# Two-layer network with attention, convolution, delta-rule memory and product-key experts

A Trainium2 kernel in raw Bass, and a series of changes to it. Each change is traced through the code, then its result is given.

The sync queue loads constants, activations and a stream of weight tiles into four `raw` slots. GpSimd splits each weight tile into a high part `wH` and a rest `wL`, two slots each, and the tensor engine multiplies them with split activations into two alternating PSUM banks. The scalar and vector engines empty those banks and, with further matmuls of the tensor engine, do the norms, attention, stick-breaking, delta-rule and expert-selection work between the products. Named semaphores order each producer and consumer: `Chain` waits after every vector instruction it wraps, `Side.wait` and `Side.at` wait for a count, and `Side.signal` only attaches an increment. At the ends of phases `meet` drains the tensor, scalar and vector engines and makes each wait for the other two.

## The inputs

The reference program's inputs, by name, type and shape:

~~~text
x: float32 [1, 512, 1024]
mem: float32 [1, 256, 1024]
positions: int32 [1, 512]
norm_mix_g: float32 [1, 1024]
w_in: float32 [1, 1024, 2560]
lam_q1: float32 [1, 64]
lam_k1: float32 [1, 64]
lam_q2: float32 [1, 64]
lam_k2: float32 [1, 64]
subln_g: float32 [1, 128]
cv_dw_w: float32 [1, 31, 512]
cv_dw_b: float32 [1, 512]
cv_ln_g: float32 [1, 512]
cv_ln_b: float32 [1, 512]
w_out: float32 [1, 1024, 1024]
norm_cross_g: float32 [1, 1024]
norm_mem_g: float32 [1, 1024]
w_cq: float32 [1, 1024, 1024]
w_ckv: float32 [1, 1024, 2048]
w_co: float32 [1, 1024, 1024]
norm_ffn_g: float32 [1, 1024]
w_up: float32 [1, 1024, 5632]
ffn_dw_w: float32 [1, 3, 5632]
w_down: float32 [1, 2816, 1024]
norm_final_g: float32 [1024]
mix_norm_w_2: float32 [1, 1024]
w_in_2: float32 [1, 1024, 9232]
sb_q_norm_w_2: float32 [1, 128]
sb_k_norm_w_2: float32 [1, 128]
gdn_conv_w_2: float32 [1, 4, 3072]
gdn_a_log_2: float32 [1, 8]
gdn_dt_bias_2: float32 [1, 8]
gdn_out_norm_w_2: float32 [1, 128]
w_branch_sb_2: float32 [1, 1024, 1024]
w_branch_gdn_2: float32 [1, 1024, 1024]
w_out_2: float32 [1, 1024, 1024]
ffn_norm_w_2: float32 [1, 1024]
peer_w_q_2: float32 [1, 1024, 2048]
peer_keys1_2: float32 [1, 8, 128, 128]
peer_keys2_2: float32 [1, 8, 128, 128]
peer_u_2: float32 [1, 16384, 1024]
peer_v_2: float32 [1, 16384, 1024]
~~~

## The kernel

This version passes the check below. Parts that the changes do not touch are left out, as marked.

~~~python
import math
from contextlib import ExitStack
import numpy as np
import concourse.bass as bass
from concourse import mybir
P = 128
F32 = mybir.dt.float32
F32R = mybir.dt.float32r
U32 = mybir.dt.uint32
I32 = mybir.dt.int32
ALU = mybir.AluOpType
ACT = mybir.ActivationFunctionType
AX = mybir.AxisListType.X
D = 1024
S = 512
KB = D // P
TB = S // P
NMEM = 256
MB = NMEM // P
EPS = 1e-6
TAPS = 31
FFB = 2816 // P
NH2 = 8
GROUPS = 16
TG = S // 32
NEG = -1e30
CONSTS = {}
# ... lines 28 to 32 left out
N_CONST = _at
PARAMS = {}
# ... lines 35 to 41 left out
N_PARAM = _at
TILE = {}
# ... lines 44 to 49 left out
N_TILES = _at
# ... lines 51 to 53 left out
    def put(name, a):
        o, n = CONSTS[name]
        c[:, o:o + n] = a
# ... lines 57 to 83 left out
    def __init__(self, eng, sem):
        self.eng, self.sem, self.n = eng, sem, 0
    def __call__(self, ins):
        ins.then_inc(self.sem, 1)
        self.n = self.n + 1
        self.eng.wait_ge(self.sem, self.n)
class Side:
    def __init__(self, eng, sems, barrier_name, others):
        self.eng, self.sems = eng, sems
        self.n = {}
        self.phase, self.me, self.others = 0, barrier_name, others
    def wait(self, name, k=1):
        self.n[name] = self.n.get(name, 0) + k
        self.eng.wait_ge(self.sems(name), self.n[name])
    def at(self, name, value):
        if value > 0:
            self.eng.wait_ge(self.sems(name), value)
    def made(self, name):
        k = self.n.get("made " + name, 0)
        self.n["made " + name] = k + 1
        return k
    def signal(self, ins, name):
        ins.then_inc(self.sems(name), 1)
    def meet(self):
        self.phase += 1
        self.eng.drain().then_inc(self.sems(self.me), 1)
        for o in self.others:
            self.eng.wait_ge(self.sems(o), self.phase)
def build(nc, a, first=True, second=True):
    with ExitStack() as ctx:
        sem_of = {}
        def sems(name):
            if name not in sem_of:
                sem_of[name] = ctx.enter_context(nc.semaphore(name))
            return sem_of[name]
        def sb(name, shape, dt=F32, on=None):
            return (on or ctx).enter_context(nc.sbuf_tensor("sb_" + name, shape, dt))
        ps = [ctx.enter_context(nc.psum_tensor(f"bank{i}", [P, 512], F32)) for i in range(8)]
        cst = sb("consts", [P, N_CONST])
        par = sb("params", [P, N_PARAM])
        xT = sb("xT", [P, KB, S])
        hH = sb("hH", [P, KB, S], F32R)
        hL = sb("hL", [P, KB, S], F32R)
        raw = sb("raw", [P, 4, D])
        wH = sb("wH", [P, 2, D], F32R)
        wL = sb("wL", [P, 2, D], F32R)
        sq = sb("sq", [P, 4, S])
        tmp = sb("tmp", [P, 4, S])
        dg = sb("dg", [P, 2, S])
        st = sb("st", [P, 5, 64])
        def C(name, i=0, n=None):
            o, w = CONSTS[name]
            return cst[:, o + i:o + i + (n or w)]
        def PM(name, i=0, n=1):
            return par[:, PARAMS[name][0] + i:PARAMS[name][0] + i + n]
        ss = sb("ss", [P, 2, 16])
        cell = sb("cell", [P, 2])
        sc = sb("sc", [P, 16])
        def over(spec, inner=()):
            with ExitStack() as e:
                got = {n: sb(n, s, d, on=e) for n, s, d in spec}
                for more in inner:
                    got.update(more())
            return got
        B = {}
        B.update(over([("kmem", [P, 8, NMEM], F32), ("vmem", [P, MB, D], F32)], (
            lambda: over([("memT", [P, 8, NMEM], F32)]),
            lambda: over([("qkT", [P, 8, S], F32), ("vT", [P, 4, S], F32), ("vtok", [P, TB, S], F32),
                          ("cpad", [P, 4, S + 32], F32), ("cacc", [P, 4, S], F32), ("cos", [P, S], F32),
                          ("sin", [P, S], F32), ("pos", [P, S], I32), ("p", [P, 2, 2, S], F32),
                          ("att", [P, 2, S], F32), ("attT", [P, 2, S], F32), ("oT", [P, 4, S], F32)]),
            lambda: over([("qx", [P, 8, S], F32), ("px", [P, 2, NMEM], F32), ("pxT", [P, 2, MB, S], F32)]))))
        B.update(over([("zH", [P, FFB, S], F32R), ("zL", [P, FFB, S], F32R), ("uab", [P, 2, 2, S + 2], F32)]))
        B.update(over([("merged", [P, 8, S], F32)], (
            lambda: over([("sbq", [P, 8, S], F32)], (
                lambda: over([("sbk", [P, 8, S], F32), ("sbv", [P, 8, S], F32), ("sbvt", [P, TB, D], F32),
                              ("tz", [P, 1280], F32), ("ls", [P, 1280], F32), ("Lp", [P, 1280], F32)]),
                lambda: over([("oH", [P, 8, S], F32R), ("oL", [P, 8, S], F32R)]))),
            lambda: over([("gq", [P, 8, S], F32)], (
                lambda: over([("gk", [P, 8, S], F32), ("gv", [P, 8, S], F32)], (
                    lambda: over([("gpad", [P, 4, S + 4], F32)]),
                    lambda: over([("kw", [P, 4, P], F32), ("vb", [P, 4, P], F32), ("er", [P, 4, P], F32),
                              ("dT", [P, 4, P], F32), ("LT", [P, 4, P], F32), ("aT", [P, 4, P], F32),
                              ("Tm", [P, 4, P], F32), ("Rm", [P, 4, P], F32), ("Xm", [P, 4, P], F32),
# ... lines 168 to 182 left out
        W = a["weights"]
        Wl = W[0:n_loop].rearrange("(j s) p f -> j s p f", s=4)
        ident, ones = C("ident"), C("ones")
        def freed(t):
            past = min(max(t - TILE["down"], 0), 22)
            return t // 2 - past // 2
        def tile_ready(E, t, j=None, per=0):
            E.eng.wait_ge(sems(f"tile_done{t % 2}"), t // 2 + 1 if j is None else t // 2 + 1 + per * j)
        def emptied(E, t, j=None, per=0):
            v = freed(t) + 1
            E.eng.wait_ge(sems(f"bank_free{t % 2}"), v if j is None else v + per * j)
        def empties(ins, t):
            ins.then_inc(sems(f"bank_free{t % 2}"), 1)
        def bank(t, w=S):
            return ps[t % 2][:, 0:w]
        def norm_act(E, groups, nk, src, nt=TB, split=False, **_):
            w = nt * P
            for g in range(groups):
# ... lines 201 to 211 left out
        def norm_pe(E, groups, nk, src, nt=TB, **_):
            w = nt * P
            E.at("var_ready", E.made("norm"))
            for g in range(groups):
                for k in range(nk):
                    E.wait("sq_ready")
                    i = E.made("sq")
                    for t in range(nt):
                        o = g * nt + t
                        mm = nc.tensor.matmul(ps[2][:, o:o + 1], sq[:, i % 4, t * P:(t + 1) * P], ones[:, 0:1],
                                              start=(g == 0 and k == 0 and t == 0), stop=True,
                                              skip_group_check=True)
                    E.signal(mm, "sq_used")
            for g in range(groups):
# ... lines 226 to 228 left out
                E.signal(nc.tensor.matmul(ps[3 + i % 2][:, 0:w], ones, dg[:, i % 2, 0:w],
                                          start=True, stop=True), "rb_ready")
        def norm_dve(E, chain, groups, nk, src, gain, scale, nt=TB, split=None, dst=None):
            w = nt * P
            m = groups * nt
            v = nc.vector
            E.wait("sq_used", groups * nk)
            E.signal(v.tensor_scalar(st[:, 0, 0:m], ps[2][:, 0:m], scale, EPS, ALU.mult, ALU.add), "var_ready")
            E.wait("std_ready")
            chain(v.reciprocal(st[:, 2, 0:m], st[:, 1, 0:m]))
            chain(v.tensor_tensor(st[:, 3, 0:m], st[:, 2, 0:m], st[:, 2, 0:m], ALU.mult))
            chain(v.tensor_tensor(st[:, 3, 0:m], st[:, 3, 0:m], st[:, 0, 0:m], ALU.mult))
            chain(v.tensor_scalar(st[:, 3, 0:m], st[:, 3, 0:m], -0.5, 1.5, ALU.mult, ALU.add))
            chain(v.tensor_tensor(st[:, 4, 0:m], st[:, 2, 0:m], st[:, 3, 0:m], ALU.mult))
            def diagonal(g):
                i = E.made("diag")
                E.at("rb_ready", i - 1)
                E.signal(v.tensor_tensor(dg[:, i % 2, 0:w].rearrange("p (a b) -> p a b", b=P),
                                         ident.unsqueeze(1).to_broadcast([P, nt, P]),
                                         st[:, 4, g * nt:(g + 1) * nt].unsqueeze(2).to_broadcast([P, nt, P]),
                                         ALU.mult), "diag_ready")
# ... lines 250 to 277 left out
        def hi_part(E, H, w=S):
            E.wait("v_ready")
            i = E.made("v")
            E.signal(nc.scalar.activation(H, tmp[:, i % 4, 0:w], ACT.Copy), "hi_ready")
        def lo_part(E, what, w=S, name="lo_ready"):
            i, (H, L) = what
            E.wait("hi_ready")
            E.signal(nc.vector.tensor_tensor(L, tmp[:, i % 4, 0:w], H.bitcast(F32), ALU.subtract), name)
        HS = lambda g, k: (hH[:, k, :], hL[:, k, :])
        X = lambda g, k: xT[:, k, :]
        def main_norm(name):
            return dict(groups=1, nk=KB, src=X, gain=lambda g, k: PM(name, k), scale=1.0 / D, split=HS)
        NORMS = {
# ... lines 291 to 298 left out
            "ln": dict(groups=1, nk=4, src=lambda g, k: B["cacc"][:, k, :], gain=lambda g, k: PM("ln_g", k),
                       scale=1.0 / 512, dst=lambda g, k: B["cacc"][:, k, :]),
            "sb": dict(groups=16, nk=1, src=lambda g, k: B["sbq" if g < 8 else "sbk"][:, g % 8, :],
                       gain=lambda g, k: sc[:, 5:6] if g < 8 else PM("sbk"), scale=1.0 / P,
                       dst=lambda g, k: B["sbq" if g < 8 else "sbk"][:, g % 8, :]),
# ... lines 304 to 310 left out
        act = nc.scalar
        offs = [0, 512, 896, 1152]
        qw = [S - P * kb for kb in range(TB)]
        def second_pe(E, products, one_tile, turn, h_hi, h_lo):
            pe = E.eng
            norm_pe(E, **NORMS["mix2"])
            E.meet()
            products("sb_qkv", 24, h_hi, h_lo)
            for b in range(8):
                emptied(E, TILE["sb_qkv"] + 16 + b)
                E.at("sbv_turned", b - 1)
                for t in range(TB):
                    mm = turn(ps[5 + b % 2][:, t * P:(t + 1) * P], B["sbv"][:, b, t * P:(t + 1) * P])
                E.signal(mm, "sbv_turn")
            E.meet()
            norm_pe(E, **NORMS["sb"])
            E.meet()
            for h in range(NH2):
                for kb in range(TB):
                    E.at("sb_L", TB * h)
                    if kb == 0:
                        E.at("sb_o_copied", h)
                    E.signal(nc.tensor.matmul(ps[4 + kb][:, 0:qw[kb]], B["sbk"][:, h, kb * P:(kb + 1) * P],
                                              B["sbq"][:, h, kb * P:S], start=True, stop=True), "sb_z")
                for kb in reversed(range(TB)):
                    E.wait("sb_L")
                    E.at("sb_la", TB * h)
                    mm = nc.tensor.matmul(ps[kb][:, 0:qw[kb]], C("low"), B["Lp"][:, offs[kb]:offs[kb] + qw[kb]],
                                          start=True, stop=True)
                    for later in range(kb + 1, TB):
                        mm = nc.tensor.matmul(ps[kb][:, P * (later - kb):qw[kb]], ones,
                                              B["Lp"][:, offs[later]:offs[later] + qw[later]],
                                              start=False, stop=True, skip_group_check=True)
                    E.signal(mm, "sb_S")
                for kb in range(TB):
                    E.at("sb_am", TB * h + TB)
                    mm = nc.tensor.matmul(ps[4][:, P * kb:S], B["sbvt"][:, kb, h * P:(h + 1) * P],
                                          B["tz"][:, offs[kb]:offs[kb] + qw[kb]], start=(kb == 0), stop=True,
                                          skip_group_check=True)
                E.signal(mm, "sb_o")
            E.meet()
            E.meet()
            products("gate_sb", 8, h_hi, h_lo)
            products("branch_sb", 8, lambda k: B["oH"][:, k, :], lambda k: B["oL"][:, k, :])
            E.meet()
            products("gdn_qkv", 24, h_hi, h_lo)
            products("ba", 1, h_hi, h_lo)
            E.meet()
            norm_pe(E, **NORMS["l2"])
            for t in range(TB):
                mm = turn(ps[5][:, t * P:(t + 1) * P], tmp[:, 0, t * P:(t + 1) * P])
            E.signal(mm, "ba_turned")
            E.wait("g_ready")
            pe.matmul(ps[6][:, 0:32], C("upi"), B["ga"][:, 1], start=True, stop=True)
            E.signal(pe.matmul(ps[6][:, 32:64], ones, B["ga"][:, 1], start=True, stop=True), "g_sums")
            E.meet()
            for n in range(2 * TB):
                tb, h0 = n // 2, 4 * (n % 2)
                ts = slice(tb * P, (tb + 1) * P)
                col = lambda x: slice(x * P, (x + 1) * P)
                E.at("gd_end", n)
                for x in range(4):
                    turn(ps[0][:, col(x)], B["gk"][:, h0 + x, ts])
                for x in range(4):
                    mm = turn(ps[1][:, col(x)], B["gv"][:, h0 + x, ts])
                E.signal(mm, "gd_turned")
                for x in range(4):
                    pe.matmul(ps[2][:, col(x)], B["gk"][:, h0 + x, ts], B["gk"][:, h0 + x, ts], start=True, stop=True)
                for x in range(4):
                    mm = pe.matmul(ps[3][:, col(x)], B["gk"][:, h0 + x, ts], B["gq"][:, h0 + x, ts], start=True, stop=True)
                E.signal(mm, "gd_kk")
                E.wait("gd_diag")
                E.signal(pe.matmul(ps[4][:, :], ones, dg[:, 0, :], start=True, stop=True), "gd_rows")
                E.wait("gd_diag")
                E.signal(pe.matmul(ps[5][:, :], ones, dg[:, 1, :], start=True, stop=True), "gd_rows")
                for lv in range(7):
                    E.wait("gd_N")
                    for x in range(4):
                        mm = pe.matmul(ps[6][:, col(x)], B["Nm"][:, x], B["Tm"][:, x], start=True, stop=True)
                    E.signal(mm, "gd_X")
                    E.wait("gd_Xc")
                    for x in range(4):
                        mm = pe.matmul(ps[7][:, col(x)], B["Rm"][:, x], B["Xm"][:, x], start=True, stop=True)
                    E.signal(mm, "gd_Y")
                    for x in range(4):
                        mm = pe.matmul(ps[6][:, col(x)], B["Xm"][:, x], B["Rm"][:, x], start=True, stop=True)
                    E.signal(mm, "gd_Y")
                for x in range(4):
                    mm = pe.matmul(ps[2][:, col(x)], B["gk"][:, h0 + x, ts], B["state"][:, h0 + x], start=True, stop=True)
                E.signal(mm, "gd_kS")
                E.wait("gd_rhs")
                for x in range(4):
                    mm = pe.matmul(ps[3][:, col(x)], B["Rm"][:, x], B["rhs"][:, x], start=True, stop=True)
                E.signal(mm, "gd_v")
                E.wait("gd_vc")
                for x in range(4):
                    pe.matmul(ps[4][:, col(x)], B["state"][:, h0 + x], B["er"][:, x], start=True, stop=False)
                    mm = pe.matmul(ps[4][:, col(x)], B["Xm"][:, x], B["aT"][:, x], start=False, stop=True)
                E.signal(mm, "gd_o")
                for x in range(4):
                    mm = pe.matmul(ps[5][:, col(x)], B["kw"][:, x], B["Xm"][:, x], start=True, stop=True)
                E.signal(mm, "gd_S")
            E.meet()
# ... lines 414 to 428 left out
            for u in range(32):
                tb, h = u // 8, u % 8
                E.at("tk_read", 2 * (u - 1))
                for c in range(2):
                    mm = pe.matmul(ps[2 + u % 2][:, c * P:(c + 1) * P], B["qp"][:, 2 * h + c, tb * P:(tb + 1) * P],
                                   B["keys"][:, 2 * h + c, :], start=True, stop=True)
                E.signal(mm, "tk_scores")
                if h == 7:
                    for c in range(3):
                        E.wait("tk_expert")
                        E.at("slots_copied", 3 * tb + c)
                        E.signal(turn(ps[4][:, 0:P], B["eg"][:, c]), "slots_turned")
            E.meet()
            with pe.Fori(0, TG) as j:
                for r in range(8):
                    pe.wait_ge(sems("gb_rows"), 8 * j + (r + 1))
                    pe.wait_ge(sems("gb_copied"), 8 * j + max(r - 1, 0))
                    for x in range(4):
                        mm = pe.matmul(ps[2 + r % 2][:, x * P:(x + 1) * P], B["gated"][:, r % 2, x], B["onehot"][:, r % 2, x],
                                       start=True, stop=True)
                    mm.then_inc(sems("gb_product"), 1)
            E.meet()
# ... lines 451 to 455 left out
                    def weighed(k):
                        if d == 0:
                            pe.wait_ge(sems("pz_ready"), 8 * j + (k + 1))
                    one_tile(t0 + 8 + d, lambda k: B["pzH"][:, k, :], lambda k: B["pzL"][:, k, :], S, j, 16, ready=weighed)
            E.meet()
        def second_act(E, eng, copy_tiles):
# ... lines 462 to 467 left out
            E.meet()
            norm_act(E, **NORMS["sb"])
            E.meet()
            for h in range(NH2):
                for kb in range(TB):
                    E.wait("sb_z")
                    E.at("sb_o", h)
                    E.signal(act.activation(B["tz"][:, offs[kb]:offs[kb] + qw[kb]], ps[4 + kb][:, 0:qw[kb]], ACT.Abs), "sb_step")
                E.wait("sb_step", 4)
                E.signal(act.activation(B["tz"][:], B["tz"][:], ACT.Exp, scale=-1.0), "sb_step")
                E.wait("sb_step")
                E.signal(act.activation(B["tz"][:], B["tz"][:], ACT.Ln, bias=1.0), "sb_t")
                for kb in reversed(range(TB)):
                    E.wait("sb_la")
                    E.at("sb_L", TB * h + TB)
                    o = slice(offs[kb], offs[kb] + qw[kb])
                    E.signal(act.activation(B["tz"][:, o], B["ls"][:, o], ACT.Exp), "sb_a")
                E.wait("sb_o")
                E.signal(act.activation(B["sbq"][:, h, :], ps[4][:, :], ACT.Copy), "sb_o_copied")
# ... lines 487 to 593 left out
        def second_dve(E, eng, chain, add_tiles):
# ... lines 595 to 606 left out
            for h in range(NH2):
                E.wait("sb_t")
                for kb in reversed(range(TB)):
                    o = slice(offs[kb], offs[kb] + qw[kb])
                    z = ps[4 + kb][:, 0:qw[kb]]
                    E.at("sb_a", TB * h)
                    chain(v.scalar_tensor_tensor(out=B["ls"][:, o], in0=z, scalar=0.0, in1=B["tz"][:, o], op0=ALU.min, op1=ALU.subtract))
                    E.at("sb_S", TB * h)
                    chain(v.scalar_tensor_tensor(out=B["Lp"][:, o], in0=z, scalar=0.0, in1=B["tz"][:, o], op0=ALU.max, op1=ALU.add))
                    d = slice(offs[kb], offs[kb] + P)
                    E.signal(v.tensor_tensor(B["Lp"][:, d], B["Lp"][:, d], C("ups"), ALU.mult), "sb_L")
                for kb in reversed(range(TB)):
                    o = slice(offs[kb], offs[kb] + qw[kb])
                    E.wait("sb_S")
                    E.signal(v.tensor_tensor(B["ls"][:, o], B["ls"][:, o], ps[kb][:, 0:qw[kb]], ALU.subtract), "sb_la")
                for kb in reversed(range(TB)):
                    d = slice(offs[kb], offs[kb] + P)
                    E.wait("sb_a")
                    E.signal(v.tensor_tensor(B["tz"][:, d], B["tz"][:, d], C("ups"), ALU.mult), "sb_am")
            E.meet()
            for h in range(NH2):
# ... lines 628 to 637 left out
            for i in range(24):
# ... lines 639 to 643 left out
                for k in range(1, 4):
                    ins = v.scalar_tensor_tensor(out=to, in0=u[:, k:S + k], scalar=w(k), in1=to, op0=ALU.mult, op1=ALU.add)
                    if k < 3:
                        chain(ins)
# ... lines 648 to 653 left out
            chain(v.tensor_copy(ga(8), bt[:, :, 0:8]))
            E.signal(v.tensor_tensor(ga(9), bt[:, :, 8:16], PM("dt", 0, 8).unsqueeze(1).to_broadcast([P, TB, 8]), ALU.add), "ba_raw")
            E.wait("ga_act", 2)
            E.at("ba_raw", 1)
            chain(v.scalar_tensor_tensor(out=ga(9), in0=ga(9), scalar=0.0, in1=ga(2), op0=ALU.max, op1=ALU.add))
            E.signal(v.scalar_tensor_tensor(out=ga(1), in0=ga(9), scalar=-1.0, in1=sc[:, 8:16].unsqueeze(1).to_broadcast([P, TB, 8]),
                                            op0=ALU.mult, op1=ALU.mult), "g_ready")
# ... lines 661 to 670 left out
            for n in range(2 * TB):
                tb, h0 = n // 2, 4 * (n % 2)
                ts = slice(tb * P, (tb + 1) * P)
                gs = lambda m: B["ga"][:, m, tb, h0:h0 + 4].unsqueeze(2).to_broadcast(bc)
                bank4 = lambda m: ps[m][:, :].rearrange("p (x t) -> p x t", x=4)
                d4 = lambda m: dg[:, m, :].rearrange("p (x t) -> p x t", x=4)
# ... lines 677 to 704 left out
                chain(v.tensor_tensor(B["rhs"][:], bank4(2), gs(8), ALU.mult))
                E.signal(v.tensor_tensor(B["rhs"][:], B["rhs"][:], B["vb"][:], ALU.add), "gd_rhs")
                E.wait("gd_o")
                chain(v.tensor_copy(B["gq"][:, h0:h0 + 4, ts], bank4(4)))
                E.wait("gd_S")
                st8 = B["state"][:, h0:h0 + 4]
                chain(v.tensor_tensor(st8, st8, gs(7), ALU.mult))
                E.signal(v.tensor_tensor(st8, st8, bank4(5), ALU.add), "gd_end")
            E.meet()
            norm_dve(E, chain, **NORMS["gdn"])
# ... lines 715 to 720 left out
            for b in range(8):
# ... lines 722 to 725 left out
                emptied(E, t)
                chain(v.tensor_tensor(B["merged"][:, b, :], B["merged"][:, b, :], tmp[:, b % 4, :], ALU.add))
            E.meet()
            for b in range(8):
# ... lines 730 to 738 left out
            for u in range(32):
                tb, h = u // 8, u % 8
                E.wait("tk_scores")
                for c in range(2):
                    s = ps[2 + u % 2][:, c * P:(c + 1) * P]
                    vals, idx = B["v12"][:, c], B["i12"][:, h, c]
                    wk = B["work"][:, c * P:(c + 1) * P]
                    chain(v.max(vals[:, u8(0)], s))
                    chain(v.max_index(idx[:, u8(0)], vals[:, u8(0)], s))
                    E.signal(v.match_replace(wk, vals[:, u8(0)], s, NEG * 1e8), "tk_read")
                    E.at("tk_read", 2 * u + c + 1)
                    chain(v.max(vals[:, u8(1)], wk))
                    chain(v.max_index(idx[:, u8(1)], vals[:, u8(1)], wk))
                cand = B["cand"][:].rearrange("p (i j) -> p i j", i=16)
                chain(v.tensor_tensor(cand, B["v12"][:, 0].unsqueeze(2).to_broadcast([P, 16, 16]),
                                      B["v12"][:, 1].unsqueeze(1).to_broadcast([P, 16, 16]), ALU.add))
                cv, ci = B["cv"][:, h], B["ci"][:, h]
                if h == 0 and tb:
                    E.at("slots_turned", 3 * tb)
                chain(v.max(cv[:, u8(0)], B["cand"][:]))
                chain(v.max_index(ci[:, u8(0)], cv[:, u8(0)], B["cand"][:]))
                chain(v.match_replace(B["work"][:], cv[:, u8(0)], B["cand"][:], NEG * 1e8))
                chain(v.max(cv[:, u8(1)], B["work"][:]))
                chain(v.max_index(ci[:, u8(1)], cv[:, u8(1)], B["work"][:]))
                if h < 7:
                    continue
                chain(v.tensor_single_scalar(B["cc"][:, 0], B["ci"][:], 4, ALU.logical_shift_right))
                chain(v.tensor_single_scalar(B["cc"][:, 1], B["ci"][:], 15, ALU.bitwise_and))
                chain(v.tensor_copy(B["cf"][:], B["cc"][:]))
                chain(v.tensor_copy(B["if12"][:], B["i12"][:]))
                eq = B["eq"][:].rearrange("p (n i) -> p n i", i=16)
                for c in range(2):
                    E.at("tk_expert", 3 * tb + c)
                    chain(v.tensor_tensor(eq, B["cf"][:, c].rearrange("p h s -> p (h s)").unsqueeze(2).to_broadcast([P, P, 16]),
                                          C("iota", 0, 16).unsqueeze(1).to_broadcast([P, P, 16]), ALU.is_equal))
                    e4 = B["eq"][:].rearrange("p (h s i) -> p h s i", h=8, i=16)
                    chain(v.tensor_tensor(e4, e4, B["if12"][:, :, c].unsqueeze(2).to_broadcast([P, 8, 16, 16]), ALU.mult))
                    E.signal(v.tensor_reduce(B["eg"][:, c], eq, AX, ALU.add), "tk_expert")
                cvs = B["cv"][:]
                chain(v.tensor_copy(B["eg"][:, 3, 0:8], B["cv"][:, :, 0]))
                E.signal(v.tensor_tensor(cvs, cvs, B["eg"][:, 3, 0:8].unsqueeze(2).to_broadcast([P, 8, 16]), ALU.subtract), "tk_centred")
                E.wait("tk_exp")
                chain(v.tensor_reduce(B["eg"][:, 3, 8:16], cvs, AX, ALU.add))
                chain(v.reciprocal(B["eg"][:, 3, 16:24], B["eg"][:, 3, 8:16]))
                E.signal(v.tensor_tensor(B["eg"][:, 2].rearrange("p (h s) -> p h s", h=8), cvs,
                                         B["eg"][:, 3, 16:24].unsqueeze(2).to_broadcast([P, 8, 16]), ALU.mult), "tk_expert")
            E.meet()
            with eng.Fori(0, TG) as j:
                e1 = B["slots"][:, 0].rearrange("p (j r x) -> p j r x", j=TG, x=4)
                for r in range(8):
                    eng.wait_ge(sems("gb_product"), 8 * j + max(r - 1, 0))
                    v.tensor_tensor(B["onehot"][:, r % 2], C("iota").unsqueeze(1).to_broadcast(bc),
                                    e1[:, bass.ds(j, 1), r].rearrange("p o x -> p (o x)").unsqueeze(2).to_broadcast(bc), ALU.is_equal)
                    for x in range(4):
                        at = lambda c: B["slots"][:, c].rearrange("p (j n) -> p j n", j=TG)[:, bass.ds(j, 1), 4 * r + x]
                        ins = v.tensor_scalar(B["gated"][:, r % 2, x], C("iota"), at(1), at(2), ALU.is_equal, ALU.mult)
                    ins.then_inc(sems("gb_rows"), 1)
            E.meet()
            t0 = TILE["peer"]
            with eng.Fori(0, GROUPS) as j:
# ... lines 799 to 813 left out
                for d in range(8):
                    t = t0 + 8 + d
                    tile_ready(E, t, j, 8)
                    v.tensor_tensor(xT[:, d, :], xT[:, d, :], bank(t), ALU.add).then_inc(sems(f"bank_free{t % 2}"), 1)
            E.meet()
        ENGINES = ("pe", "act", "dve")
        def side(eng, me):
            return Side(eng, sems, f"{me}_idle", [f"{o}_idle" for o in ENGINES if o != me])
        @block.sync
        def _(sp):
            sp.dma_start(cst[:], a["consts"]).then_inc(sems("consts_in"), 16)
            sp.dma_start(par[:], a["params"]).then_inc(sems("consts_in"), 16)
            if first:
                sp.dma_start(B["memT"][:], a["memT"].rearrange("(k p) t -> p k t", p=P)).then_inc(sems("mem_in"), 16)
            sp.dma_start(xT[:], a["xT"].rearrange("(k p) t -> p k t", p=P)).then_inc(sems("x_in"), 16)
            for s in range(4):
                sp.dma_start(raw[:, s, :], Wl[0, s]).then_inc(sems(f"raw_in{s}"), 16)
            with sp.Fori(1, n_loop // 4) as j:
                for s in range(4):
                    sp.wait_ge(sems("weights_split"), 4 * j + (s - 3))
                    sp.dma_start(raw[:, s, :], Wl[bass.ds(j, 1), s].rearrange("o p f -> p (o f)")).then_inc(
                        sems(f"raw_in{s}"), 16)
            for t in range(n_loop, N_TILES):
                sp.wait_ge(sems("weights_split"), t - 3)
                sp.dma_start(raw[:, t % 4, :], W[t]).then_inc(sems(f"raw_in{t % 4}"), 16)
        @block.gpsimd
        def _(pool):
            nc.gpsimd.memset(cell[:], 0.0).then_inc(sems("cell_clear"), 1)
            pool.wait_ge(sems("cell_clear"), 1)
            def split_tile(s, t, landed, used, done):
                pool.wait_ge(sems(f"raw_in{s}"), landed)
                pool.wait_ge(sems(f"tile_done{s % 2}"), used)
                nc.gpsimd.tensor_tensor(cell[:, 0:1], cell[:, 1:2], cell[:, 1:2], ALU.add)
                nc.gpsimd.tensor_scalar(wH[:, s % 2, :], raw[:, s, :], 1.0, 0.0, ALU.mult, ALU.add).then_inc(
                    sems("weights_hi"), 1)
                pool.wait_ge(sems("weights_hi"), done)
                nc.gpsimd.tensor_tensor(wL[:, s % 2, :], raw[:, s, :], wH[:, s % 2, :].bitcast(F32),
                                        ALU.subtract).then_inc(sems("weights_split"), 1)
            with pool.Fori(0, n_loop // 4) as j:
                for s in range(4):
                    split_tile(s, None, 16 * j + 16, 2 * j + s // 2, 4 * j + (s + 1))
            for t in range(n_loop, N_TILES):
                split_tile(t % 4, t, 16 * (t // 4) + 16, t // 2, t + 1)
        @block.tensor
        def _(pe):
            E = side(pe, "pe")
            def three(out, w, H, L, k, w_slot, start, stop):
                c = slice(P * k, P * k + P)
                pe.matmul(out, wH[:, w_slot, c], H, start=start, stop=False)
                pe.matmul(out, wH[:, w_slot, c], L, start=False, stop=False)
                return pe.matmul(out, wL[:, w_slot, c], H, start=False, stop=stop)
            def one_tile(t, H, L, w=S, j=None, step=0, ready=None):
                def plus(n, per):
                    return n if j is None else n + per * j
                pe.wait_ge(sems("weights_split"), plus(t + 1, step))
                if t >= 2 or j is not None:
                    pe.wait_ge(sems(f"bank_free{t % 2}"), plus(freed(t), step // 2))
                for k in range(8):
                    if ready:
                        ready(k)
                    mm = three(bank(t, w), w, H(k), L(k), k, t % 2, k == 0, k == 7)
                mm.then_inc(sems(f"tile_done{t % 2}"), 1)
            def products(name, n, H, L, w=S, at=0):
                t0 = TILE[name] + at
                if n >= 4:
                    with pe.Fori(0, n // 2) as j:
                        for s in range(2):
                            one_tile(t0 + s, H, L, w, j, 2)
                    for t in range(t0 + n // 2 * 2, t0 + n):
                        one_tile(t, H, L, w)
                else:
                    for t in range(t0, t0 + n):
                        one_tile(t, H, L, w)
            def turn(out, in_):
                return nc.tensor.transpose(out, in_, ident)
            h_hi = lambda k: hH[:, k, :]
            h_lo = lambda k: hL[:, k, :]
            pe.wait_ge(sems("consts_in"), 32)
            if first:
                norm_pe(E, **NORMS["mem"])
# ... lines 894 to 914 left out
                for b in range(8):
                    E.at("roped", b - 1)
                    E.signal(nc.tensor.matmul(ps[3 + b % 2][:, :], C("swap"), B["qkT"][:, b, :], start=True,
                                              stop=True), "swapped")
                E.meet()
                units = [(h, i) for h in range(4) for i in range(TB)]
                def scores(u):
                    h, i = units[u]
                    E.at("probs", 2 * (u - 1))
                    for c in range(2):
                        r = slice(64 * c, 64 * c + 64)
                        E.signal(nc.tensor.matmul(ps[2 + 2 * (u % 2) + c][:, 0:P * (i + 1)],
                                                  B["qkT"][r, h, i * P:(i + 1) * P],
                                                  B["qkT"][r, 4 + h, 0:P * (i + 1)], start=True, stop=True), "scores")
                scores(0)
                for u, (h, i) in enumerate(units):
# ... lines 931 to 933 left out
                    E.at("attT", u)
                    for kb in range(i + 1):
                        mm = turn(ps[6][:, kb * P:(kb + 1) * P], B["att"][:, u % 2, kb * P:(kb + 1) * P])
                    E.signal(mm, "att_turned")
                    E.at("attT", u + 1)
                    if i == 0:
                        E.at("oT", h)
                    for kb in range(i + 1):
                        mm = nc.tensor.matmul(ps[7][:, i * P:(i + 1) * P], B["vtok"][:, kb, h * P:(h + 1) * P],
                                              B["attT"][:, u % 2, kb * P:(kb + 1) * P], start=(kb == 0), stop=(kb == i))
                    E.signal(mm, "pv")
                E.meet()
# ... lines 946 to 1008 left out
        def _(eng):
            E = side(eng, "act")
            eng.wait_ge(sems("consts_in"), 32)
            def copy_tiles(name, n, to, w=S, at=0, func=ACT.Copy):
                for b in range(n):
                    t = TILE[name] + at + b
                    tile_ready(E, t)
                    empties(act.activation(to(b), bank(t, w), func), t)
# ... lines 1017 to 1049 left out
                def probabilities(u):
                    w = P * (units[u][1] + 1)
                    E.at("att", u - 1)
                    for c in range(2):
                        E.wait("row_max")
                        E.signal(act.activation(B["p"][:, u % 2, c, 0:w], ps[2 + 2 * (u % 2) + c][:, 0:w], ACT.Exp,
                                                bias=ss[:, u % 2, 2 + c:3 + c], scale=0.125,
                                                accum_out=ss[:, u % 2, 4 + c:5 + c]), "probs")
# ... lines 1058 to 1128 left out
        def _(eng):
            E = side(eng, "dve")
            chain = Chain(eng, sems("dve_step"))
            eng.wait_ge(sems("consts_in"), 32)
            def add_tiles(name, n=8):
                for b in range(n):
                    t = TILE[name] + b
                    tile_ready(E, t)
                    empties(v.tensor_tensor(xT[:, b, :], xT[:, b, :], bank(t), ALU.add), t)
# ... lines 1138 to 1196 left out
                def maxima(u):
                    i = units[u][1]
                    for c in range(2):
                        b = ps[2 + 2 * (u % 2) + c]
                        E.wait("scores")
                        chain(v.tensor_tensor(b[:, i * P:(i + 1) * P], b[:, i * P:(i + 1) * P], C("causal"), ALU.add))
                        chain(v.tensor_reduce(ss[:, u % 2, c:c + 1], b[:, 0:P * (i + 1)], AX, ALU.max))
                        E.signal(v.tensor_scalar(ss[:, u % 2, 2 + c:3 + c], ss[:, u % 2, c:c + 1], -0.125, None, ALU.mult), "row_max")
# ... lines 1205 to 1295 left out
def pack(w):
    k, m = w.shape
    return w.reshape(k // P, P, m // P, P).transpose(2, 1, 0, 3).reshape(m // P, P, k)
def columns(v, n):
    return np.asarray(v).reshape(n, P).T
def first_weights(i):
    w_in, ckv, up, down = i["w_in"][0], i["w_ckv"][0], i["w_up"][0], i["w_down"][0]
    u = pack(w_in[:, 1536:])
    ups = pack(up)
    pairs = lambda t, n: np.stack([t[:n], t[n:]], 1).reshape(2 * n, P, D)
    downs = down.reshape(FFB, P, 8, P).transpose(2, 0, 1, 3).reshape(22, 8, P, P).transpose(0, 2, 1, 3).reshape(22, P, D)
    return [pack(ckv), pairs(u, 4), pack(w_in[:, :1536]), pack(i["w_out"][0]), pack(i["w_cq"][0]),
            pack(i["w_co"][0]), pairs(ups, FFB), downs]
def parameters(i):
    one = lambda v, n: columns(v, n)
    taps = lambda w, n: np.asarray(w).reshape(w.shape[0], n, P).transpose(2, 1, 0).reshape(P, -1)
    rows = lambda v: np.broadcast_to(np.asarray(v).reshape(1, -1), (P, np.asarray(v).size))
    got = [one(i["norm_mix_g"], 8), one(i["norm_cross_g"], 8), one(i["norm_mem_g"], 8), one(i["norm_ffn_g"], 8),
           one(i["norm_final_g"], 8), one(i["mix_norm_w_2"], 8), one(i["ffn_norm_w_2"], 8), one(i["subln_g"], 1),
           taps(i["cv_dw_w"][0], 4), one(i["cv_dw_b"], 4), one(i["cv_ln_g"], 4), one(i["cv_ln_b"], 4),
           taps(i["ffn_dw_w"][0], 44), one(i["sb_q_norm_w_2"], 1), one(i["sb_k_norm_w_2"], 1),
           taps(i["gdn_conv_w_2"][0], 24), one(i["gdn_out_norm_w_2"], 1),
           rows(i["lam_q1"]), rows(i["lam_k1"]), rows(i["lam_q2"]), rows(i["lam_k2"]),
           rows(i["gdn_a_log_2"]), rows(i["gdn_dt_bias_2"])]
    return np.concatenate(got, 1)
def second_weights(i):
    w = i["w_in_2"][0]
    ba = np.concatenate([w[:, 7168:7184], np.zeros((D, P - 16), w.dtype)], 1)
    u = i["peer_u_2"][0].reshape(GROUPS, 8, P, KB, P).transpose(0, 1, 4, 3, 2).reshape(GROUPS, 8, P, D)
    d = i["peer_v_2"][0].reshape(GROUPS, 8, P, KB, P).transpose(0, 3, 2, 1, 4).reshape(GROUPS, 8, P, D)
    return [pack(w[:, :3072]), pack(w[:, 7184:8208]), pack(i["w_branch_sb_2"][0]), pack(w[:, 3072:6144]), pack(ba),
            pack(w[:, 6144:7168]), pack(w[:, 8208:9232]), pack(i["w_branch_gdn_2"][0]), pack(i["w_out_2"][0]),
            pack(i["peer_w_q_2"][0]), np.concatenate([u, d], 1).reshape(16 * GROUPS, P, D)]
def laid_out(i):
    keys = np.stack([i["peer_keys1_2"][0], i["peer_keys2_2"][0]], 1)
    return {
        "weights": np.concatenate(first_weights(i) + second_weights(i)),
        "consts": constants(),
        "params": np.ascontiguousarray(parameters(i)),
        "xT": np.ascontiguousarray(i["x"][0].T),
        "memT": np.ascontiguousarray(i["mem"][0].T),
        "pos": np.ascontiguousarray(i["positions"][0]),
        "keys": np.ascontiguousarray(keys.transpose(0, 1, 3, 2).reshape(2 * NH2, P, P)),
    }
def kernel(**inputs):
    import concourse.bacc as bacc
    from concourse.bass_utils import run_bass_kernel_spmd
    arrays = laid_out({k: np.asarray(v) for k, v in inputs.items()})
    nc = bacc.Bacc("TRN2", target_bir_lowering=False, num_devices=1)
    a = {k: nc.dram_tensor(f"in_{k}", v.shape, mybir.dt.from_np(v.dtype), kind="ExternalInput").ap()
         for k, v in arrays.items()}
    a["out"] = nc.dram_tensor("out_xT", (D, S), F32, kind="ExternalOutput").ap()
    a["gates"] = nc.dram_tensor("gates", (TG, P, P, 32), F32, kind="Internal").ap()
    build(nc, a)
    r = run_bass_kernel_spmd(nc, [{f"in_{k}": v for k, v in arrays.items()}], core_ids=[0])
    return np.ascontiguousarray(r.results[0]["out_xT"].T)[None]
~~~

## The check

Each version is built for the chip and then run in the instruction-level simulator with its race detector on. The run must end, and the outputs must be finite and agree with the reference within bounds. A version can fail by a data race (a PSUM bank conflict among them), a semaphore race, a deadlock, NaN or inf, wrong values, a read of memory that it has not written, or a refusal by the build. The simulator fills memory that was never written with NaN and refuses most reads of bytes that still belong to an earlier tile.

## Change 1, to the kernel above

This one passes the check and is taken as given; a later change starts from it.

~~~diff
--- before.py
+++ after.py
@@ -838,12 +838,11 @@
                 sp.dma_start(raw[:, t % 4, :], W[t]).then_inc(sems(f"raw_in{t % 4}"), 16)
         @block.gpsimd
         def _(pool):
-            nc.gpsimd.memset(cell[:], 0.0).then_inc(sems("cell_clear"), 1)
-            pool.wait_ge(sems("cell_clear"), 1)
+            pool.wait_ge(sems("consts_in"), 32)
             def split_tile(s, t, landed, used, done):
+                pool.wait_ge(sems("consts_in"), 32)
                 pool.wait_ge(sems(f"raw_in{s}"), landed)
                 pool.wait_ge(sems(f"tile_done{s % 2}"), used)
-                nc.gpsimd.tensor_tensor(cell[:, 0:1], cell[:, 1:2], cell[:, 1:2], ALU.add)
                 nc.gpsimd.tensor_scalar(wH[:, s % 2, :], raw[:, s, :], 1.0, 0.0, ALU.mult, ALU.add).then_inc(
                     sems("weights_hi"), 1)
                 pool.wait_ge(sems("weights_hi"), done)
~~~

## Change 2, to the kernel above

~~~diff
--- before.py
+++ after.py
@@ -345,7 +345,7 @@
                 for kb in range(TB):
                     E.at("sb_am", TB * h + TB)
                     mm = nc.tensor.matmul(ps[4][:, P * kb:S], B["sbvt"][:, kb, h * P:(h + 1) * P],
-                                          B["tz"][:, offs[kb]:offs[kb] + qw[kb]], start=(kb == 0), stop=True,
+                                          B["tz"][:, offs[kb]:offs[kb] + qw[kb]], start=(kb == 0), stop=(kb == TB - 1),
                                           skip_group_check=True)
                 E.signal(mm, "sb_o")
             E.meet()
~~~

The change sets `stop` only on the last of the four matmuls that sum the `sbvt` by `tz` products into `ps[4]`, instead of on all four. Two things are to be checked: whether all four still add into `ps[4]` over their overlapping columns, and whether every column of `ps[4]` is final and readable when `sb_o` releases the copy into `sbq`.

`start=(kb == 0)` is untouched. With `TB` = 4 the outputs `ps[4][:, P * kb:S]` are columns 0–511, 128–511, 256–511 and 384–511. The first matmul clears the written-bits of the bank, overwrites all 512 columns and sets their bits. The other three write only columns whose bit is set, so each adds. The Trainium skill's page "PSUM — Partial Sum Buffer" states that the end flag has no observable effect and that bits stay set until the next starting matmul. All four products are summed.

`E.signal(mm, "sb_o")` is attached to the fourth matmul, and matmuls complete in program order, so the increment follows all four writes. Columns 0–383 receive no matmul with `stop` set, but the flag moves no data, and all four carry `skip_group_check=True`, which by its name takes them out of the group check. For head h the scalar engine waits for `sb_o` to reach h + 1 before it copies `ps[4][:, :]`. The following head's first write of this bank waits on `sb_o_copied`. Every column read is final.

Verdict: it passes the check.

Result: the version passed the check.

## Change 3, on top of change 1

~~~diff
--- before.py
+++ after.py
@@ -137,7 +137,6 @@
         def PM(name, i=0, n=1):
             return par[:, PARAMS[name][0] + i:PARAMS[name][0] + i + n]
         ss = sb("ss", [P, 2, 16])
-        cell = sb("cell", [P, 2])
         sc = sb("sc", [P, 16])
         def over(spec, inner=()):
             with ExitStack() as e:
@@ -340,7 +339,7 @@
                     for later in range(kb + 1, TB):
                         mm = nc.tensor.matmul(ps[kb][:, P * (later - kb):qw[kb]], ones,
                                               B["Lp"][:, offs[later]:offs[later] + qw[later]],
-                                              start=False, stop=True, skip_group_check=True)
+                                              start=False, stop=(later == TB - 1), skip_group_check=True)
                     E.signal(mm, "sb_S")
                 for kb in range(TB):
                     E.at("sb_am", TB * h + TB)
~~~

The change removes the `cell` buffer and sets `stop` on the `ones` by `Lp` matmuls into `ps[kb]` only when `later` is `TB - 1`. Two things are to be checked: whether no instruction still refers to `cell`, and whether every column of `ps[kb]` holds its full sum and is readable when `sb_S` releases the subtraction into `ls`.

In the kernel `cell` is an operand of the GpSimd `memset` and of the `tensor_tensor` ahead of the split. The version it starts from has neither: `split_tile` there goes from its waits to the `tensor_scalar` from `raw` into `wH`, and then to the subtraction into `wL`. The line `cell = sb("cell", [P, 2])` thus served no instruction, and removing it leaves no name unresolved.

For `kb` = 3 the inner loop is empty, and the `low` matmul alone writes `ps[3][:, 0:128]` with `start=True, stop=True`. For `kb` = 0 it writes 512 columns, and `later` = 1, 2, 3 add onto columns 128–511, 256–511 and 384–511. Columns 128–383 now end on a matmul without `stop`. That flag changes neither data nor written-bits. The `low` matmul closes its whole range itself, and the `ones` matmuls carry `skip_group_check=True`, so no group is left open.

`sb_S` is attached to the last matmul of each `kb`, and matmuls complete in program order. The vector engine waits once per `kb`, in the same reversed order, so each subtraction reads the full sum.

Verdict: it passes the check.

Result: the version passed the check.

## Change 4, to the kernel above

~~~diff
--- before.py
+++ after.py
@@ -340,7 +340,7 @@
                     for later in range(kb + 1, TB):
                         mm = nc.tensor.matmul(ps[kb][:, P * (later - kb):qw[kb]], ones,
                                               B["Lp"][:, offs[later]:offs[later] + qw[later]],
-                                              start=False, stop=True, skip_group_check=True)
+                                              start=False, stop=(later == TB - 1), skip_group_check=True)
                     E.signal(mm, "sb_S")
                 for kb in range(TB):
                     E.at("sb_am", TB * h + TB)
~~~

The change sets `stop` on the `ones` by `Lp` matmuls into `ps[kb]` only when `later` is `TB - 1`, instead of on each one. Two things are to be checked: whether each of them still adds to what the `low` matmul left in `ps[kb]`, and whether every column of `ps[kb]` is final and readable when `sb_S` lets the vector engine subtract it from `ls`.

The `low` matmul keeps `start=True, stop=True` and writes `ps[kb][:, 0:qw[kb]]`, with `qw` = 512, 384, 256, 128. It clears the bank's written-bits, overwrites these columns and sets their bits. Each `ones` matmul has `start=False` and writes columns `P * (later - kb)` to `qw[kb]`, which lie inside that range. For `kb` = 1 these are 128–383 and then 256–383. Every target bit is set, and `stop` clears none, so each of them adds to what `low` left.

For `kb` = 1, columns 128–255 last receive a matmul with `later` = 2, which no longer sets `stop`. The flag has no effect on data. The group check is skipped for the `ones` matmuls by `skip_group_check=True`, while `low` closes columns 0–383 by its own `stop=True`.

`E.signal(mm, "sb_S")` sits on the final matmul of the `kb`, and matmuls complete in program order, so the increment follows all writes. The vector engine performs one `E.wait("sb_S")` per `kb`, four per head, in the same reversed order. The next head's writes wait on `E.at("sb_la", TB * h)`, so the subtraction reads final columns.

Verdict: it passes the check.

Result: the version passed the check.

## Change 5, on top of change 4

~~~diff
--- before.py
+++ after.py
@@ -768,7 +768,6 @@
                 chain(v.tensor_copy(B["if12"][:], B["i12"][:]))
                 eq = B["eq"][:].rearrange("p (n i) -> p n i", i=16)
                 for c in range(2):
-                    E.at("tk_expert", 3 * tb + c)
                     chain(v.tensor_tensor(eq, B["cf"][:, c].rearrange("p h s -> p (h s)").unsqueeze(2).to_broadcast([P, P, 16]),
                                           C("iota", 0, 16).unsqueeze(1).to_broadcast([P, P, 16]), ALU.is_equal))
                     e4 = B["eq"][:].rearrange("p (h s i) -> p h s i", h=8, i=16)
~~~

The change removes the vector engine's wait on `tk_expert` before each `is_equal` that writes `eq`, leaving the signals on `tk_expert` as they were. Two things are to be checked: whether the `tensor_reduce` into `eg[:, c]` has read `eq` before the next `is_equal` overwrites it, and whether `eg[:, c]` is transposed into `ps[4]` before the next `tb` rewrites it.

Within one `tb`, each `c` runs `is_equal` into `eq`, a product in place, and a `tensor_reduce` from `eq` into `eg[:, c]`. `chain` waits on `dve_step` after the first two. `E.signal` around the reduce only attaches an increment of `tk_expert`. With the wait gone, at `tb` = 0 and `c` = 1 the `is_equal` that rewrites `eq` follows the `c` = 0 reduce directly. The latest wait passed is the one for the product ahead of that reduce. The removed wait, with value 3 * 0 + 1 = 1, was the one that named the reduce's increment.

Position on the vector queue is not completion: the flush between ops is a start-to-start gap and no data-visibility fence. The read of `eq` and the write over it are unordered for the race detector.

`eg[:, c]` is protected elsewhere. For each `tb` the tensor engine waits on `tk_expert` three times, transposes `eg[:, 0]` to `eg[:, 2]` and signals `slots_turned` three times. The next `tb` passes `E.at("slots_turned", 3 * tb)` at `h` = 0, before any rewrite. That place holds; the overwrite of `eq` is a data race.

Verdict: it fails with a data race.

Result: the version failed with a data race.

~~~text
RaceCondition: Single-core race (core 0)
WRITE(sb_eq) without proper synchronization with prior op READ(sb_eq) which is DVE instruction #1693, but this WRITE is only synchronized with DVE instructions through #1692.
Prior Instruction I-10841 : DVE TensorReduce wait:S[dve_step]>=817 out=[dt.float32@sb_eg_set:[[512, 128], [1, 128]]] in=[dt.float32@sb_eq_set:[[2048, 128], [16, 128], [1, 16]]] op=AluOpType.add axis=AxisListType.X  update:S[tk_expert]++1
Current Instruction I-10842 : DVE TensorTensor out=[dt.float32@sb_eq_set:[[2048, 128], [1, 2048]]] in=[dt.float32@sb_cf_set+128:[[256, 128], [1, 128], [0, 16]], dt.float32@sb_consts_set+1792:[[1921, 128], [0, 128], [1, 16]]] op=AluOpType.is_equal  update:S[dve_step]++1
~~~
